# A change to a kernel

A Trainium2 kernel in Tile. Each change is traced through the code before it is run; then its result is given, and at the end why.

## The inputs

From the reference program:

~~~python
D_MODEL = 1024
BATCH = 1
SEQ = 256
DEPTH = 1
CONV_CH = 512
CONV_KERNEL = 31
ATTN_HEADS = 4
ATTN_HEAD_DIM = 64
ATTN_V_DIM = 2 * ATTN_HEAD_DIM
ATTN_WIDTH = ATTN_HEADS * ATTN_V_DIM
MIX_WIDTH = CONV_CH + ATTN_WIDTH
IN_COLS = 2 * CONV_CH + 3 * ATTN_WIDTH
N_EXPERTS = 32
TOP_K = 4
D_FF = D_MODEL
SWIGLU_LIMIT = 7.0
SWIGLU_ALPHA = 1.702
Q_BLOCK = 128
ROW_BLOCK = 256
N_MOD = 6
EPS = 1e-5
kernel_name = "hymba_conformer_diffattn_moe_adaln"
_drawn_inputs = setup_inputs
def setup_inputs(seed: int = 0) -> dict:
    key = jax.random.key(seed)
    ks = jax.random.split(key, 24)
    L, D, E = DEPTH, D_MODEL, N_EXPERTS
    n = lambda k, shape, s: jax.random.normal(k, shape, jnp.float32) * s
    return {
        "x": n(ks[0], (BATCH, SEQ, D), 1.0),
        "c": n(ks[1], (BATCH, D), 1.0),
        "w_ada": n(ks[2], (L, D, N_MOD * D), 0.5 * D ** -0.5),
        "b_ada": n(ks[3], (L, N_MOD * D), 0.02),
        "norm1_g": 1.0 + n(ks[4], (L, D), 0.02),
        "w_in": n(ks[5], (L, D, IN_COLS), D ** -0.5),
        "q_norm_g": 1.0 + n(ks[6], (L, ATTN_HEAD_DIM), 0.02),
        "k_norm_g": 1.0 + n(ks[7], (L, ATTN_HEAD_DIM), 0.02),
        "lambda_q1": n(ks[8], (L, ATTN_HEAD_DIM), 0.1),
        "lambda_k1": n(ks[9], (L, ATTN_HEAD_DIM), 0.1),
        "lambda_q2": n(ks[10], (L, ATTN_HEAD_DIM), 0.1),
        "lambda_k2": n(ks[11], (L, ATTN_HEAD_DIM), 0.1),
        "subln_g": 1.0 + n(ks[12], (L, ATTN_V_DIM), 0.02),
        "conv_w": n(ks[13], (L, CONV_KERNEL, CONV_CH), CONV_KERNEL ** -0.5),
        "conv_b": n(ks[14], (L, CONV_CH), 0.02),
        "conv_ln_g": 1.0 + n(ks[15], (L, CONV_CH), 0.02),
        "conv_ln_b": n(ks[16], (L, CONV_CH), 0.02),
        "w_out": n(ks[17], (L, MIX_WIDTH, D), MIX_WIDTH ** -0.5),
        "norm2_g": 1.0 + n(ks[18], (L, D), 0.02),
        "w_router": n(ks[19], (L, D, E), D ** -0.5),
        "b_router": n(ks[20], (L, E), 0.01),
        "w_gate_up": n(ks[21], (L, E, D, 2 * D_FF), D ** -0.5),
        "b_gate_up": n(ks[22], (L, E, 2 * D_FF), 0.02),
        "w_down": n(ks[23], (L, E, D_FF, D), D_FF ** -0.5),
        "b_down": n(jax.random.fold_in(key, 99), (L, E, D), 0.02),
    }
def setup_inputs(seed=0):
    import zlib
    import numpy as np
    out = dict(_drawn_inputs(seed))
    spreads = {}
    factors = {'norm1_g': 6.111,
     'q_norm_g': 8.0,
     'k_norm_g': 8.0,
     'lambda_q1': 3.524,
     'lambda_k1': 8.0,
     'lambda_q2': 8.0,
     'subln_g': 7.83,
     'conv_b': 8.0,
     'conv_ln_g': 8.0,
     'conv_ln_b': 8.0,
     'norm2_g': 3.878,
     'b_router': 4.593,
     'b_gate_up': 8.0,
     'b_down': 8.0}
    for name, (base, spread) in spreads.items():
        noise = np.random.default_rng([zlib.crc32(name.encode()), seed]).standard_normal(out[name].shape)
        drawn = base * np.exp(spread * noise) if base else spread * noise
        out[name] = __import__('jax').numpy.asarray(drawn.astype(out[name].dtype))
    for name, factor in factors.items():
        out[name] = (out[name] * factor).astype(out[name].dtype)
    return out
~~~

## The kernel

This version passes the check below. Parts that the changes do not touch are left out, as marked.

~~~python
import concourse.bass as bass
import concourse.tile as tile
from concourse import mybir
F32 = mybir.dt.float32
BF = mybir.dt.bfloat16
I32 = mybir.dt.int32
AF = mybir.ActivationFunctionType
OP = mybir.AluOpType
AX = mybir.AxisListType
ET = mybir.EngineType
PSUM = bass.MemoryType.PSUM
T = 256
NT = 2
KD = 8
NE = 32
EPS = 1e-5
LAM0 = 0.2
SLOPES = [2.0 ** (-2 * (h + 1)) for h in range(4)]
PC = {}
_n = 0
for _name, _w in (("c", 8), ("n1", 8), ("n2", 8), ("bada", 48), ("cw", 124), ("cb", 4), ("lg", 4), ("lb", 4),
                  ("qg", 1), ("kg", 1), ("sg", 1), ("lam", 256), ("br", 32), ("wr", 256)):
    PC[_name] = (_n, _n + _w)
    _n += _w
NPAR = _n
def hybrid_layer(tc, xT_d, par_d, ada_d, win_d, wout_d, bgu_d, bdn_d, wgu_d, wdn_d, out_d):
    nc = tc.nc
    V, A, G, TE = nc.vector, nc.scalar, nc.gpsimd, nc.tensor
    opened = []
    def pool(**kw):
        p = tc.tile_pool(reuse_waits="tile", **kw)
        r = p.__enter__()
        opened.append((r, p))
        return r
    def close(r):
# ... lines 36 to 42 stand in the diff
    nc.sync.dma_start(par, par_d)
    xT = cp.tile([128, KD, T], F32, name="xT")
    for i in range(2):
        nc.sync.dma_start(xT[:, 4 * i:4 * i + 4], xT_d[:, 4 * i:4 * i + 4])
    def pc(name, i=None, j=None):
        a, b = PC[name]
# ... lines 49 to 100 stand in the diff
    G.iota(dgrid, pattern=[[1, 128]], base=0, channel_multiplier=-1)
    iota = cp.tile([128, T], F32, name="iota")
# ... lines 103 to 113 stand in the diff
        y = t.bitcast(F32)
        for i in range(3):
            V.tensor_tensor(u, y, y, OP.mult)
            between()
            V.scalar_tensor_tensor(u, u, -0.5, m, op0=OP.mult, op1=OP.mult)
            between()
            V.scalar_tensor_tensor(r if i == 2 else y, u, 1.5, y, op0=OP.add, op1=OP.mult)
            between()
        return r
    order = tc.manual_schedule(engines={ET.PE, ET.DVE, ET.Activation, ET.SP, ET.Pool})
    order.__enter__()
    zero = mid.tile([128, 512], BF, name="zero")
    V.memset(zero, 0.0)
    identf = cp.tile([128, 128], F32, name="identf")
    V.tensor_scalar(identf, dgrid, 0.0, None, op0=OP.is_equal)
# ... lines 129 to 134 stand in the diff
        TE.matmul(pcr[i % 2], zero[:, 0:128], zero, start=True, stop=True)
    cs = mid.tile([128, KD], F32, name="cs")
    A.activation(cs, pc("c"), AF.Sigmoid)
    V.tensor_mul(cs, cs, pc("c"))
    crow = cp.tile([128, 1024], F32, name="crow")
    for h in range(2):
# ... lines 141 to 146 stand in the diff
            w = ADA[s, q][:, i * 1024:i * 1024 + 1024]
            V.scalar_tensor_tensor(w, w, 1.0, crow, op0=OP.mult, op1=OP.mult,
                                   accum_out=modT[:, s, 2 * q + i:2 * q + i + 1])
        if 1 not in halves:
            return
        m = modT[:, s, 2 * q:2 * q + 2]
        V.tensor_add(m, m, pc("bada", 8 * s + 2 * q, 8 * s + 2 * q + 2))
# ... lines 154 to 173 stand in the diff
                A.activation(hT[:, k], hT[:, k], AF.Identity, scale=a1[:, k:k + 1], bias=modT[:, 0, k:k + 1])
# ... lines 175 to 284 stand in the diff
        if t == 0:
            SQ[w] = mid.tile([128, NT, 8], F32, name=f"sq{w}")
        sq = early.tile([128, 512], F32, name="sqq")
        A.activation(sq, PQ[w, t], AF.Square)
        V.tensor_reduce(SQ[w][:, t], sq.rearrange("p (g i) -> p g i", i=64), axis=AX.X, op=OP.add)
    def head_norm(w):
        r = rms_scale(SQ[w].rearrange("p a b -> p (a b)"), 64, 16, f"q{w}")
        for t in range(NT):
            qn = early.tile([128, 8, 64], F32, name="qn", bufs=2)
            V.tensor_mul(qn, PQ[w, t].rearrange("p (g i) -> p g i", i=64),
                         r[:, 8 * t:8 * t + 8, None].to_broadcast([128, 8, 64]))
            PQ[w, t] = qn
    def head_turn(w, t):
        qn = PQ[w, t]
        tp = ps_s.tile([128, 4, 128], F32, name="pt", bufs=2)
# ... lines 300 to 347 stand in the diff
    def head_out(i, **kw):
        sq = early.tile([128, 4, 128], F32, name="sqq")
        A.activation(sq, PO[i], AF.Square)
        ss = mid.tile([128, 4], F32, name="sso", bufs=2)
        V.tensor_reduce(ss, sq, axis=AX.X, op=OP.add)
        ro = rms_scale(ss, 128, 4, f"o{i}", **kw)
        V.tensor_mul(osb[:, 4 * i:4 * i + 4], PO[i], ro[:, :, None].to_broadcast([128, 4, 128]))
    def head_mix(h):
        pt = ps_s.tile([128, NT, 128], F32, name="pt", bufs=2)
        for t in range(NT):
# ... lines 358 to 447 stand in the diff
            o = (k % 2) * 1024 + d * 128
            TE.matmul(po4[d // 2][:, d % 2], WO[i][k // 2][:, o:o + 128], mixT[:, 4 * i + k],
                      start=first and k == 0 and d % 2 == 0, stop=last and k == 3, skip_group_check=True)
# ... lines 451 to 472 stand in the diff
    rv = rms_scale(vs, 1, NT, "c")
    for d in range(2, 5):
        out_proj(d, 1, (2, 3))
    rbc = ps_s.tile([128, T], F32, name="pt", bufs=2)
    for t in range(NT):
        TE.transpose(rbc[:, t * 128:t * 128 + 128], rv[:, t:t + 1].to_broadcast([128, 128]), identf)
# ... lines 479 to 503 stand in the diff
        counter[0] += 1
        return pl.tile([128, 2048], F32, name="w")
    def wchunk(src):
        t = wtile()
        nc.sync.dma_start(t, src)
# ... lines 509 to 516 stand in the diff
    G.memset(ones1, 1.0)
    def residual(d):
        V.scalar_tensor_tensor(x2[:, d], po4[d // 2][:, d % 2], modT[:, 2, d:d + 1], xT[:, d],
                               op0=OP.mult, op1=OP.add)
        S2[d] = late.tile([128, T], F32, name="s2", bufs=2)
        A.activation(S2[d] if d else s2all, x2[:, d], AF.Square)
        if 0 < d < 7:
            G.tensor_tensor(s2all, s2all, S2[d], OP.add)
    def route(d):
        for t in range(NT):
            ts = slice(t * 128, t * 128 + 128)
            TE.matmul(pl[:, t], x2[:, d, ts], wr[:, d], start=d == 0 and t == 0, stop=d == KD - 1,
                      skip_group_check=True)
    def squares(s2, first):
        for t in range(NT):
            TE.matmul(ss2[:, t:t + 1], s2[:, t * 128:t * 128 + 128], ones1, start=first and t == 0, stop=not first,
                      skip_group_check=True)
    def turn_x(t, q):
        px = ps_s.tile([128, 4, 128], F32, name="pt", bufs=2)
        for i in range(4):
# ... lines 537 to 550 stand in the diff
        if d in (6, 7):
            turn_x(d - 6, 0)
    squares(s2all, True)
    route(KD - 1)
    squares(S2[7], False)
    for t in range(NT):
        turn_x(t, 1)
    warm = ps_s.tile([128, 512], F32, name="pt", bufs=2)
    for i in range(8):
        TE.matmul(warm, zero[:, 0:128], zero, start=True, stop=True)
    r2 = rms_scale(ss2, 1024, NT, "2")
    L = cp.tile([128, NT, NE], F32, name="L")
    m8 = cp.tile([128, NT, 8], F32, name="m8")
    mk = cp.tile([128, NT, NE], F32, name="mk")
    eq = mid.tile([128, NT, NE], F32, name="eq")
    need = mid.tile([128, NT], F32, name="need")
    cum = mid.tile([128, NT, NE], F32, name="cum")
    ge = cp.tile([128, NT, NE], F32, name="ge")
    nmx = cp.tile([128, NT], F32, name="nmx")
    gs = cp.tile([128, NT], F32, name="gs")
    mkb = mid.tile([128, NT, NE], BF, name="mkb")
    for t in range(NT):
        V.scalar_tensor_tensor(L[:, t], pl[:, t], r2[:, t:t + 1], rbias, op0=OP.mult, op1=OP.add)
    for t in range(NT):
        V.max(m8[:, t], L[:, t])
    fourth = m8[:, :, 3:4].to_broadcast([128, NT, NE])
    V.tensor_tensor(eq, L, fourth, OP.is_equal)
    V.tensor_tensor(mk, L, fourth, OP.is_gt)
    V.tensor_reduce(need, mk, axis=AX.X, op=OP.add, negate=True)
    for t in range(NT):
        V.tensor_tensor_scan(cum[:, t], eq[:, t], eq[:, t], 0.0, op0=OP.add, op1=OP.max)
    V.tensor_scalar(need, need, 4.0, None, op0=OP.add)
    for t in range(NT):
        V.scalar_tensor_tensor(eq[:, t], cum[:, t], need[:, t:t + 1], eq[:, t], op0=OP.is_le, op1=OP.mult)
    V.tensor_add(mkb, mk, eq)
    pp = ps_s.tile([128, 3, NE], F32, name="pt", bufs=2)
    TE.matmul(pp[:, 0], before, mkb[:, 0], start=True, stop=True)
    TE.matmul(pp[:, 1], onesb, mkb[:, 0], start=True, stop=False)
    TE.matmul(pp[:, 1], before, mkb[:, 1], start=False, stop=True)
    TE.matmul(pp[:, 2], onesb, mkb[:, 0], start=True, stop=False)
    TE.matmul(pp[:, 2], onesb, mkb[:, 1], start=False, stop=True)
    warm = ps_s.tile([128, 512], F32, name="pt", bufs=2)
    for i in range(6):
        TE.matmul(warm, zero[:, 0:128], zero, start=True, stop=True)
    V.tensor_add(mk, mk, eq)
    pos = cp.tile([128, NT, NE], F32, name="pos")
# ... lines 597 to 603 stand in the diff
        if k % 2:
            A.activation(dst, src, AF.Identity, scale=a2[:, k:k + 1], bias=sh2[:, k:k + 1])
        else:
            V.tensor_scalar(dst, src, a2[:, k:k + 1], sh2[:, k:k + 1], op0=OP.mult, op1=OP.add)
    def hots(es, name, weight):
        hot = wk.tile([128, NT, 2, 64], F32, name=name)
        for t in range(NT):
            for i, e in enumerate(es):
                V.tensor_scalar(hot[:, t, i], iota[:, 0:64], pos[:, t, e:e + 1], weight(t, e),
                                op0=OP.is_equal, op1=OP.mult)
        return hot.rearrange("p a b c -> p a (b c)")
    def gate_hots(es):
        return hots(es, "hotg", lambda t, e: ge[:, t, e:e + 1])
    def prep_hot(p):
        PP[p] = hots((2 * p, 2 * p + 1), "hot", lambda t, e: r2[:, t:t + 1])
        XG[p] = wk.tile([128, KD, 128], F32, name="xg", bufs=2)
    def gather(p, q, tag="misc"):
        px = ps_e.tile([128, 4, 128], F32, name=tag)
        for i in range(4):
            k = 4 * q + i
            for t in range(NT):
                TE.matmul(px[:, i], xtok[:, t, k * 128:k * 128 + 128], PP[p][:, t], start=t == 0, stop=t == NT - 1)
        return px
    def gathered(p, q, px):
        for i in range(4):
            affine(XG[p][:, 4 * q + i], px[:, i], 4 * q + i)
    def prep_s(p, hot, tag="pg"):
        px = ps_e.tile([128, NT, 128], F32, name=tag)
        for t in range(NT):
            TE.transpose(px[:, t], hot[:, t], identf)
        S[p] = wk.tile([128, NT, 128], F32, name="s", bufs=2)
        A.activation(S[p], px, AF.Copy)
    def scatter(p):
        for d in range(KD):
            TE.matmul(Y[d // 2][:, d % 2], O[p][:, d * 128:d * 128 + 128], S[p].rearrange("p a b -> p (a b)"),
                      start=False, stop=False, skip_group_check=True)
    def scatter_one(d):
        TE.matmul(Y[d // 2][:, d % 2], O[NE // 2 - 1][0:64, d * 128:d * 128 + 128],
                  S[NE // 2 - 1].rearrange("p a b -> p (a b)")[0:64], start=False, stop=False, skip_group_check=True)
    def bias(e, g, tag=None):
        P = ps_e.tile([128, 512], F32, name=tag or ("pg", "pu")[g])
        for n in range(2):
            o = g * 1024 + n * 512
            TE.matmul(P[64 * n:64 * n + 64], ehot[:, e:e + 1].to_broadcast([96, 64]), b3[:, o:o + 512],
                      start=True, stop=False)
        return P
    def gate_up(P, xg, W, between=None):
        for k in range(KD):
            if between:
                between(k)
            for n in range(2):
                o = (k % 2) * 1024 + n * 512
                TE.matmul(P[64 * n:64 * n + 64], xg[:, k], W[k // 2][:, o:o + 512], start=False, stop=k == KD - 1)
        return P
    def act_g(P, sg=None):
        gp = wk.tile([128, 512], F32, name="gp")
        V.tensor_scalar(gp, P, 7.0, None, op0=OP.min)
        if sg is None:
            sg = wk.tile([128, 512], F32, name="sg")
        A.activation(sg, gp, AF.Sigmoid, scale=1.702)
        V.tensor_mul(sg, gp, sg)
        return sg
    def act_u(P, sg, out=None):
        y = wk.tile([128, 512], F32, name="gp")
        V.tensor_scalar(y, P, -7.0, 7.0, op0=OP.max, op1=OP.min)
        out = y if out is None else out
        V.scalar_tensor_tensor(out, y, 1.0, sg, op0=OP.add, op1=OP.mult)
        return out
    def turn(y, yT=None):
        px = ps_e.tile([128, 4, 128], F32, name="pu")
        for j in range(4):
            TE.transpose(px[:, j], y[:, j * 128:j * 128 + 128], identf)
        if yT is None:
            yT = wk.tile([128, 4, 128], F32, name="yT")
        A.activation(yT[:, 0:2], px[:, 0:2], AF.Copy)
        V.tensor_copy(yT[:, 2:4], px[:, 2:4])
        return yT
    def down_part(W, f, n):
        if W is LAST:
# ... lines 683 to 685 left out
    def down(yT, W):
        P = ps_e.tile([128, 512], F32, name="pd")
        for f in range(8):
            for n in range(2):
                half, j = divmod(f, 4)
# ... lines 691 to 693 left out
    def extra_hot(e, b):
        hot = wk.tile([128, NT, 64], F32, name="hx")
        for t in range(NT):
            V.tensor_scalar(hot[:, t], iota[:, 64 * b:64 * b + 64], pos[:, t, e:e + 1], r2[:, t:t + 1],
                            op0=OP.is_equal, op1=OP.mult)
        return hot
    def extra_gate(e, b, W, hot):
        xg = more2.rearrange("p (k s) -> p k s", k=KD)
        for q, tag in enumerate(("misc", "pd")):
# ... lines 703 to 710 left out
        for t in range(NT):
            V.tensor_scalar(hg[:, t], iota[:, None, 64 * b:64 * b + 64].to_broadcast([128, 2, 64]),
                            pos[:, t, e:e + 1], ge[:, t, e:e + 1], op0=OP.is_equal, op1=OP.mult)
        act_g(gate_up(bias(e, 0), xg, W), more3)
        px = ps_e.tile([128, NT, 128], F32, name="misc")
        for t in range(NT):
            TE.transpose(px[:, t], more1[:, t * 128:t * 128 + 128], identf)
        A.activation(more1.rearrange("p (a b) -> p a b", a=NT), px, AF.Copy)
    def extra_up(e, W):
        xg = more2.rearrange("p (k s) -> p k s", k=KD)
        act_u(gate_up(bias(e, 1, "pg"), xg, W), more3, more3)
    def extra_down(W):
        P = down(turn(more3, more2.rearrange("p (a b) -> p a b", a=4)), W)
        V.tensor_copy(more2[0:64], P[0:64])
        A.activation(more2[64:128], P[64:128], AF.Copy)
        for d in range(KD):
            hs = slice(d // 4 * 64, d // 4 * 64 + 64)
            TE.matmul(Y[d // 2][:, d % 2], more2[hs, (d % 4) * 128:(d % 4) * 128 + 128], more1[hs],
                      start=False, stop=False, skip_group_check=True)
# ... lines 730 to 737 left out
    def expert_weights(e, again=False):
# ... lines 739 to 741 left out
        for n in range(2):
            for g in range(2):
# ... lines 744 to 747 left out
                LAST.append(t)
        return gu, LAST
    close(late)
    close(ps_s)
    close(mid)
    wk = pool(name="work", bufs=1, side="left")
    ps_y = pool(name="ps_y", bufs=1, space=PSUM, side="left")
    ps_e = pool(name="ps_e", bufs=1, space=PSUM, side="right")
# ... lines 756 to 763 left out
    PG = bias(0, 0)
    V.tensor_reduce(counts[:, NE:NE + 1], counts[:, :NE], axis=AX.X, op=OP.max)
    V.tensor_scalar(counts[:, NE + 1:], counts[:, NE - 1:NE], 64.0, counts[:, NE:NE + 1], op0=OP.add, op1=OP.max)
    V.tensor_copy(cnt, counts)
    V.tensor_scalar(nmx, m8[:, :, 0], -1.0, None, op0=OP.mult)
    for t in range(NT):
        A.activation(ge[:, t], L[:, t], AF.Exp, bias=nmx[:, t:t + 1])
    V.tensor_mul(ge, ge, mk)
    V.tensor_reduce(gs, ge, axis=AX.X, op=OP.add)
    V.reciprocal(gs, gs)
    V.tensor_mul(ge, ge, gs[:, :, None].to_broadcast([128, NT, NE]))
# ... lines 775 to 777 left out
    def turn_gates(k):
        if k == 6:
            pgt = ps_e.tile([128, T], F32, name="pu")
            for t in range(NT):
                TE.transpose(pgt[0:32, t * 128:t * 128 + 128], ge[:, t], identf)
            V.tensor_copy(gT, pgt[0:32])
    for e in range(NE):
        p, i = divmod(e, 2)
        W, D = expert_weights(e)
        xg = XG[p][:, :, 64 * i:64 * i + 64]
        hx = extra_hot(e, 1)
        sg = act_g(gate_up(PG, xg, W[0:4], None if e else turn_gates))
# ... lines 790 to 814 left out
        if e == 0:
            for d in range(KD):
                TE.matmul(Y[d // 2][:, d % 2], bdn[:, d * 128:d * 128 + 128], gT, start=d % 2 == 0, stop=False,
                          skip_group_check=True)
        if last:
            break
        PG = bias(e + 1, 0)
# ... lines 822 to 859 left out
    with tc.If(late_n > 128):
        for j in range(4):
            TE.matmul(Y[j].rearrange("p a b -> p (a b)"), nil[:, 0:128], nil, start=True, stop=False,
                      skip_group_check=True)
# ... lines 864 to 866 left out
    with tc.If(most_n > 128):
        for e in range(NE):
            n = count(e, every)
            with tc.If(n > 128):
                W, D = expert_weights(e, True)
# ... lines 872 to 880 left out
def kernel(**inputs):
# ... lines 882 to 916 left out
    args = [nc.dram_tensor(k, v.shape, mybir.dt.from_np(v.dtype), kind="ExternalInput").ap()
            for k, v in arrays.items()]
    args.append(nc.dram_tensor("out_0_dram", (128, 8, 256), F32, kind="ExternalOutput").ap())
# ... lines 920 to 924 left out
~~~

## The check

Each version is built for the chip and then run in the instruction-level simulator with its race detector on. The run must end, and the outputs must be finite and agree with the reference within bounds. A version can fail by a data race, a semaphore race, a deadlock, NaN or inf, wrong values, a read of memory that it has not written, or a refusal by the build. The simulator fills memory that was never written with NaN and refuses most reads of bytes that still belong to an earlier tile. Tile gives a tile its slot at its first write; tiles of one tag take their slots in the order in which the code first writes them, while other ready work may be reordered; a deadlock over slots is found when the kernel is built.

## Change 1, to the kernel above

~~~diff
--- before.py
+++ after.py
@@ -36,7 +36,8 @@
         i = [j for j, (a, _) in enumerate(opened) if a is r][0]
         opened.pop(i)[1].__exit__(None, None, None)
     cp = pool(name="keep", bufs=1, side="left")
-    ringA = pool(name="ringA", bufs=12, side="left")
+    ringA = pool(name="ringA", bufs=8, side="left")
+    ringW = pool(name="ringW", bufs=4, side="left")
     mid = pool(name="mid", bufs=1, side="left")
     early = pool(name="early", bufs=1, side="right")
     par = mid.tile([128, NPAR], F32, name="par")
@@ -49,52 +50,44 @@
         if i is None:
             return par[:, a:b]
         return par[:, a + i:a + (i + 1 if j is None else j)]
-    def chunk(src):
-        t = ringA.tile([128, 2048], F32, name="w")
+    def chunk(src, pl=ringA):
+        t = pl.tile([128, 2048], F32, name="w")
         nc.sync.dma_start(t, src)
         return t
     ADA, WI, WO = {}, {}, {}
-    def mod_product(i):
-        w = ADA[5, i // 2][:, i % 2 * 1024:i % 2 * 1024 + 1024]
-        G.tensor_mul(w, w, crow)
-    def mod_sum(i):
-        w = ADA[5, i // 2][:, i % 2 * 1024:i % 2 * 1024 + 1024]
-        A.activation(w, w, AF.Copy, accum_out=modT[:, 5, i:i + 1])
     def load_ada(s, q):
         ADA[s, q] = chunk(ada_d[s, q])
     pad = early.tile([128, 4, T + 30], F32, name="pad")
     acc = early.tile([128, 4, T], F32, name="acc")
     mean512 = early.tile([128, 128], F32, name="mean512")
     lp = early.tile([128, 2, 64], F32, name="lp")
-    hT = early.tile([128, KD, T], F32, name="hT")
-    pre1 = early.tile([128, T], F32, name="prod", bufs=5)
-    rest = early.tile([128, T], F32, name="rest")
+    sq1 = early.tile([128, KD, T], F32, name="hT")
+    qT = early.tile([128, 4, T], F32, name="qT")
+    kT = early.tile([128, 4, T], F32, name="kT")
+    alibi = early.tile([128, 4, NT, T], BF, name="alibi")
+    bgu = early.tile([NE, 2048], F32, name="s8")
+    vt = early.tile([128, NT, 512], F32, name="vt")
     b3m = early.tile([NE, 2048], BF, name="osb")
     dist = early.tile([128, NT, T], F32, name="sqq")
-    vt = early.tile([128, NT, 512], F32, name="vt")
-    kT = early.tile([128, 4, T], F32, name="kT")
-    bgu = early.tile([NE, 2048], F32, name="s8")
-    sq1 = early.tile([128, KD, T], F32, name="qz")
-    alibi = early.tile([128, 4, NT, T], BF, name="alibi")
     for q in range(4):
         load_ada(1, q)
         load_ada(0, q)
         WI[0, q] = chunk(win_d[q])
         if q == 0:
             nc.sync.dma_start(bgu, bgu_d)
-    for w in range(3):
+    for w in range(2):
         for c in range(2):
             WI[1 + w, c] = chunk(win_d[4 + 2 * w + c])
-        if w < 2:
-            load_ada(4, 2 * w)
-            load_ada(4, 2 * w + 1)
-        if w == 1:
-            load_ada(3, 0)
-            load_ada(3, 1)
-    for s, q in [(3, 2), (3, 3)] + [(2, q) for q in range(4)]:
-        load_ada(s, q)
+    for q in range(4):
+        load_ada(4, q)
+    for c in range(2):
+        WI[3, c] = chunk(win_d[8 + c])
+    diags = [ringW.tile([128, 2048], F32, name="w") for i in range(2)]
+    for s in (3, 2):
+        for q in range(4):
+            load_ada(s, q)
     for i in (1, 0):
-        WO[i] = [chunk(wout_d[i, c]) for c in range(2)]
+        WO[i] = [chunk(wout_d[i, c], ringW) for c in range(2)]
     for q in range(4):
         load_ada(5, q)
     dgrid = mid.tile([128, 128], I32, name="dgrid")
@@ -103,11 +96,9 @@
     G.iota(iota, pattern=[[1, T]], base=1, channel_multiplier=0, allow_small_or_imprecise_dtypes=True)
     G.iota(dist, pattern=[[-128, NT], [1, T]], base=0, channel_multiplier=-1,
            allow_small_or_imprecise_dtypes=True)
-    def rms_scale(ss, n, width, tag, pl=None, between=lambda: None, pre=None, **kw):
-        names = ["prod"] * 4 if pl else [x + tag for x in ("rm", "rr", "rsi", "rsu")]
-        m, r, t, u = [pre if i == 0 and pre is not None else (pl or (cp if tag == "2" and i == 1 else mid)).tile([128, width], I32 if i == 2 else F32,
-                                                                         name=x, **kw)
-                      for i, x in enumerate(names)]
+    def rms_scale(ss, n, width, tag, between=lambda: None):
+        m, r, t, u = [(cp if tag == "2" and i == 1 else mid).tile([128, width], I32 if i == 2 else F32, name=x + tag)
+                      for i, x in enumerate(("rm", "rr", "rsi", "rsu"))]
         V.tensor_scalar(m, ss, 1.0 / n, EPS, op0=OP.mult, op1=OP.add)
         between()
         V.tensor_scalar(t, m.bitcast(I32), -0.5, 1597463007.0, op0=OP.mult, op1=OP.add)
@@ -129,6 +120,10 @@
     V.memset(mean512, 1.0 / 512)
     V.memset(pad[:, :, 0:15], 0.0)
     V.memset(pad[:, :, 15 + T:], 0.0)
+    quad = mid.tile([128, 1], F32, name="quad")
+    V.memset(quad, 0.0)
+    for i in range(4):
+        V.memset(quad[32 * i:32 * i + 1], 1.0)
     ps_c = pool(name="ps_c", bufs=1, space=PSUM, side="right")
     pcr = [ps_c.tile([128, 512], F32, name=f"cr{i}") for i in range(2)]
     for i in range(8):
@@ -141,6 +136,8 @@
         for k in range(4):
             TE.transpose(pcr[h][:, k * 128:k * 128 + 128], cs[:, 4 * h + k:4 * h + k + 1].to_broadcast([128, 128]),
                          identf)
+    for h in range(2):
+        A.activation(crow[:, 512 * h:512 * h + 512], pcr[h], AF.Copy)
     modT = cp.tile([128, 6, KD], F32, name="modT")
     def mod(s, q, halves=(0, 1)):
         for i in halves:
@@ -154,20 +151,30 @@
     for q in range(4):
         part = slice(2 * q, 2 * q + 2)
         A.activation(sq1[:, part], xT[:, part], AF.Square)
-    for h in range(2):
-        A.activation(crow[:, 512 * h:512 * h + 512], pcr[h], AF.Copy)
-    ss1 = ps_c.tile([128, T], F32, name="rb")
+    ssr = ps_c.tile([128, T], F32, name="ss")
     for k in range(KD):
-        TE.matmul(ss1, mean512, sq1[:, k], start=k == 0, stop=k == KD - 1)
-    r1 = rms_scale(ss1, 2, T, "1", early, pre=pre1, bufs=5)
-    pcv = [ps_c.tile([128, 2, T], F32, name=f"cv{j}") for j in range(4)]
+        g = k % 4 * 32
+        TE.matmul(ssr[g:g + 32], mean512[:, 0:32], sq1[:, k], start=k < 4, stop=k > 3)
+    ssrow = mid.tile([128, T], F32, name="ssrow")
+    A.activation(ssrow, ssr, AF.Copy)
+    ss1 = ps_c.tile([128, NT], F32, name="ss")
+    for t in range(NT):
+        TE.matmul(ss1[:, t:t + 1], ssrow[:, t * 128:t * 128 + 128], quad, start=True, stop=True)
     a1 = mid.tile([128, KD], F32, name="a1")
     def scale1(q):
         ks = slice(2 * q, 2 * q + 2)
         V.scalar_tensor_tensor(a1[:, ks], modT[:, 1, ks], 1.0, pc("n1", 2 * q, 2 * q + 2), op0=OP.add, op1=OP.mult)
+    mod(1, 0)
+    scale1(0)
+    r1 = rms_scale(ss1, 2, NT, "1")
+    mod(0, 0)
+    rb = ps_c.tile([128, T], F32, name="rb")
+    for t in range(NT):
+        TE.transpose(rb[:, t * 128:t * 128 + 128], r1[:, t:t + 1].to_broadcast([128, 128]), identf)
+    hT = early.tile([128, KD, T], F32, name="hT")
     def norm_x(q):
         ks = slice(2 * q, 2 * q + 2)
-        G.tensor_mul(hT[:, ks], xT[:, ks], r1[:, None, :].to_broadcast([128, 2, T]))
+        V.tensor_mul(hT[:, ks], xT[:, ks], rb[:, None, :].to_broadcast([128, 2, T]))
     def make_h(q):
         for k in range(2 * q, 2 * q + 2):
             if k % 2:
@@ -175,110 +182,111 @@
             else:
                 V.tensor_scalar(hT[:, k], hT[:, k], a1[:, k:k + 1], modT[:, 0, k:k + 1],
                                 op0=OP.mult, op1=OP.add)
-    def conv_in(q, j, g):
-        for kk in range(2):
-            k = 2 * q + kk
-            o = kk * 1024 + g * 512 + j * 128
-            TE.matmul(pcv[j][:, g], WI[0, q][:, o:o + 128], hT[:, k], start=k == 0 and g == 0,
-                      stop=k == KD - 1, skip_group_check=True)
-    qz = early.tile([128, 2, 4, T], F32, name="qz")
-    norm_x(0)
-    norm_x(1)
-    G.memset(qz, 0.0)
-    norm_x(2)
-    norm_x(3)
-    CUT = 28
-    slow = [(2, i) for i in range(5)]
-    for i in range(31):
-        slow += [(3, i)] + [(2, i + 5)] * (i < 26)
-    slow += [(1, i) for i in range(CUT)]
-    fast = [(j, i) for i in range(31) for j in (1, 0) if j == 0 or i >= CUT]
-    def tap(j, i):
-        return pad[:, j, i:i + T], pc("cw", 31 * j + i)
-    def slow_taps(n):
-        for _ in range(min(n, len(slow))):
-            j, i = slow.pop(0)
-            x, w = tap(j, i)
+    pcv = [ps_c.tile([128, 2, T], F32, name=f"cv{j}") for j in range(4)]
+    def conv_in(q, j):
+        for g in range(2):
+            for kk in range(2):
+                k = 2 * q + kk
+                o = kk * 1024 + g * 512 + j * 128
+                TE.matmul(pcv[j][:, g], WI[0, q][:, o:o + 128], hT[:, k], start=k == 0 and g == 0,
+                          stop=k == KD - 1, skip_group_check=True)
+    JS = (2, 3, 1, 0)
+    todo = [(j, i) for j in JS[:3] for i in range(31)]
+    dtodo, ptodo = list(range(31)), list(range(31))
+    def taps(n):
+        for _ in range(min(n, len(todo))):
+            j, i = todo.pop(0)
+            x, w = pad[:, j, i:i + T], pc("cw", 31 * j + i)
             if i == 0:
-                A.activation(acc[:, j], x, AF.Identity, scale=w, bias=pc("cb", j))
+                V.tensor_scalar(acc[:, j], x, w, pc("cb", j), op0=OP.mult, op1=OP.add)
             else:
-                prod = early.tile([128, T], F32, name="prod", bufs=5)
-                A.activation(prod, x, AF.Copy, scale=w)
-                G.tensor_tensor(acc[:, j], acc[:, j], prod, OP.add)
-    def fast_taps(n):
-        for _ in range(min(n, len(fast))):
-            j, i = fast.pop(0)
-            x, w = tap(j, i)
-            if j == 0 and i == 0:
-                V.tensor_scalar(acc[:, 0], x, w, pc("cb", 0), op0=OP.mult, op1=OP.add)
-            elif i == CUT and j == 1:
-                V.tensor_scalar(rest, x, w, None, op0=OP.mult)
-            else:
-                a = acc[:, 0] if j == 0 else rest
-                V.scalar_tensor_tensor(a, x, w, a, op0=OP.mult, op1=OP.add)
+                V.scalar_tensor_tensor(acc[:, j], x, w, acc[:, j], op0=OP.mult, op1=OP.add)
+    def diag(i):
+        return diags[i // 16][:, i % 16 * 128:i % 16 * 128 + 128]
+    def make_diags(n):
+        for _ in range(min(n, len(dtodo))):
+            i = dtodo.pop(0)
+            A.activation(diag(i), identf, AF.Copy, scale=pc("cw", i))
+    CV = []
+    def pe_taps(n):
+        if not CV:
+            CV.append(ps_s.tile([128, T], F32, name="pc"))
+        for _ in range(min(n, len(ptodo))):
+            i = ptodo.pop(0)
+            TE.matmul(CV[0], diag(i), pad[:, 0, i:i + T], start=i == 0, stop=i == 30)
     tiny = mid.tile([128, 1], F32, name="tiny")
     def table(f):
         A.activation(tiny, identf[:, 0:1], f)
-    for q in range(4):
+    b3 = cp.tile([96, 2048], BF, name="b3")
+    identb = mid.tile([128, 128], BF, name="identb")
+    before = mid.tile([128, 128], BF, name="before")
+    onesb = mid.tile([128, 128], BF, name="onesb")
+    ehot = cp.tile([96, NE], BF, name="ehot")
+    eh = early.tile([96, 3, NE], F32, name="eh")
+    lam = mid.tile([128, 2], F32, name="lam")
+    gq8 = mid.tile([128, 1], F32, name="gq8")
+    sg8 = mid.tile([128, 1], F32, name="sg8")
+    norm_x(0)
+    make_h(0)
+    A.activation(b3[0:32], bgu, AF.Copy)
+    A.activation(dist, dist, AF.Abs)
+    V.tensor_sub(bgu, bgu, b3[0:32])
+    norm_x(1)
+    V.tensor_scalar(identb, dgrid, 0.0, None, op0=OP.is_equal)
+    V.tensor_scalar(before, dgrid, 0.0, None, op0=OP.is_gt)
+    V.memset(onesb, 1.0)
+    for j in JS:
+        conv_in(0, j)
+    mod(1, 1)
+    scale1(1)
+    mod(0, 1)
+    make_h(1)
+    A.activation(b3m, bgu, AF.Copy)
+    for h in range(2):
+        A.activation(alibi[:, h], dist, AF.Copy, scale=-SLOPES[h])
+    norm_x(2)
+    norm_x(3)
+    V.tensor_sub(bgu, bgu, b3m)
+    for j in JS:
+        conv_in(1, j)
+    for q in (2, 3):
         mod(1, q)
         scale1(q)
         mod(0, q)
         make_h(q)
-        if q == 3:
+        if q == 2:
+            A.activation(b3[32:64], b3m, AF.Copy)
+            A.activation(b3[64:96], bgu, AF.Copy)
+            for h in range(2, 4):
+                A.activation(alibi[:, h], dist, AF.Copy, scale=-SLOPES[h])
+            for i in range(3):
+                V.tensor_scalar(eh[:, i], dgrid[:96, :NE], -32.0 * i, None, op0=OP.is_equal)
+            V.tensor_add(eh[:, 0], eh[:, 0], eh[:, 1])
+            V.tensor_add(ehot, eh[:, 0], eh[:, 2])
+            for i in range(2):
+                V.tensor_mul(lp[:, i], pc("lam", 128 * i, 128 * i + 64), pc("lam", 128 * i + 64, 128 * i + 128))
+            V.tensor_reduce(lam, lp, axis=AX.X, op=OP.add)
+            make_diags(12)
+            V.tensor_scalar(gq8, pc("qg"), 0.125, None, op0=OP.mult)
+            V.tensor_scalar(sg8, pc("sg"), 1.0 - LAM0, None, op0=OP.mult)
+        else:
             table(AF.Sigmoid)
-        for j in (2, 3, 1, 0):
-            for g in range(2):
-                conv_in(q, j, g)
+        for j in JS:
+            conv_in(q, j)
             if q == 3:
                 sg = early.tile([128, T], F32, name="sg", bufs=3)
                 A.activation(sg, pcv[j][:, 1], AF.Sigmoid)
                 V.tensor_mul(pad[:, j, 15:15 + T], pcv[j][:, 0], sg)
-                slow_taps((5, 6, 0, 0)[(2, 3, 1, 0).index(j)])
-        if q == 0:
-            b3 = cp.tile([96, 2048], BF, name="b3")
-            A.activation(b3[0:32], bgu, AF.Copy)
-            G.tensor_tensor(bgu, bgu, b3[0:32], OP.subtract)
-            identb = mid.tile([128, 128], BF, name="identb")
-            V.tensor_scalar(identb, dgrid, 0.0, None, op0=OP.is_equal)
-            before = mid.tile([128, 128], BF, name="before")
-            V.tensor_scalar(before, dgrid, 0.0, None, op0=OP.is_gt)
-            onesb = mid.tile([128, 128], BF, name="onesb")
-            V.memset(onesb, 1.0)
-            A.activation(dist, dist, AF.Abs)
-            for h in range(2):
-                A.activation(alibi[:, h], dist, AF.Copy, scale=-SLOPES[h])
-        if q == 1:
-            A.activation(b3m, bgu, AF.Copy)
-            G.tensor_tensor(bgu, bgu, b3m, OP.subtract)
-            A.activation(b3[32:64], b3m, AF.Copy)
-            for h in range(2, 4):
-                A.activation(alibi[:, h], dist, AF.Copy, scale=-SLOPES[h])
-            ehot = cp.tile([96, NE], BF, name="ehot")
-            eh = early.tile([96, 3, NE], F32, name="eh")
-            for i in range(3):
-                V.tensor_scalar(eh[:, i], dgrid[:96, :NE], -32.0 * i, None, op0=OP.is_equal)
-            V.tensor_add(eh[:, 0], eh[:, 0], eh[:, 1])
-            V.tensor_add(ehot, eh[:, 0], eh[:, 2])
-            lam = mid.tile([128, 2], F32, name="lam")
-            for i in range(2):
-                V.tensor_mul(lp[:, i], pc("lam", 128 * i, 128 * i + 64), pc("lam", 128 * i + 64, 128 * i + 128))
-            V.tensor_reduce(lam, lp, axis=AX.X, op=OP.add)
-            gq8 = mid.tile([128, 1], F32, name="gq8")
-            V.tensor_scalar(gq8, pc("qg"), 0.125, None, op0=OP.mult)
-            sg8 = mid.tile([128, 1], F32, name="sg8")
-            V.tensor_scalar(sg8, pc("sg"), 1.0 - LAM0, None, op0=OP.mult)
-        if q == 2:
-            A.activation(b3[64:96], bgu, AF.Copy)
+                taps(4)
     close(ps_c)
     ps_s = pool(name="ps_s", bufs=1, space=PSUM, side="right")
     mixT = mid.tile([128, KD, T], F32, name="mixT")
     pall = early.tile([128, 8, T], F32, name="s8")
     osb = early.tile([128, 8, 128], F32, name="osb")
     PQ, SQ = {}, {}
-    def proj(w, t, ks=range(KD)):
-        if ks[0] == 0:
-            PQ[w, t] = ps_s.tile([128, 512], F32, name="pq", bufs=4)
-        for k in ks:
+    def proj(w, t):
+        PQ[w, t] = ps_s.tile([128, 512], F32, name="pq", bufs=4)
+        for k in range(KD):
             TE.matmul(PQ[w, t], hT[:, k, t * 128:t * 128 + 128],
                       WI[1 + w, k // 4][:, (k % 4) * 512:(k % 4) * 512 + 512], start=k == 0, stop=k == KD - 1)
     def head_squares(w, t):
@@ -300,48 +308,48 @@
         for h in range(4):
             TE.transpose(tp[:, h], qn[:, 2 * h:2 * h + 2].rearrange("p a b -> p (a b)"), identf)
         ts = slice(t * 128, t * 128 + 128)
-        if w == 0:
-            A.activation(qz[0:64, 0, :, ts], tp[0:64], AF.Copy, scale=gq8[0:64])
-            A.activation(qz[64:128, 1, :, ts], tp[64:128], AF.Copy, scale=gq8[64:128])
-        else:
-            A.activation(kT[:, :, ts], tp, AF.Copy, scale=pc("kg"))
+        A.activation((qT, kT)[w][:, :, ts], tp, AF.Copy, scale=(gq8, pc("kg"))[w])
     SC, SM = {}, {}
-    def scores(u):
-        h, t = divmod(u, 2)
-        SC[u] = sp = ps_s.tile([128, 2, T], F32, name="pq", bufs=4)
+    def scores(h):
+        SC[h] = sp = [ps_s.tile([128, NT, T], F32, name="pq", bufs=4) for c in range(2)]
+        for t in range(NT):
+            for c in range(2):
+                cs_ = slice(64 * c, 64 * c + 64)
+                TE.matmul(sp[c][:, t], qT[cs_, h, t * 128:t * 128 + 128], kT[cs_, h], start=t == 0, stop=False,
+                          skip_group_check=True)
         for c in range(2):
-            TE.matmul(sp[:, c], qz[:, c, h, t * 128:t * 128 + 128], kT[:, h], start=c == 0, stop=False,
-                      skip_group_check=True)
-        TE.matmul(sp, identb, alibi[:, h, t, None, :].to_broadcast([128, 2, T]), start=False, stop=True,
-                  skip_group_check=True)
-    def softmax(u):
-        sp = SC.pop(u)
-        nm = early.tile([128, 2], F32, name="nm", bufs=2)
-        V.tensor_reduce(nm, sp, axis=AX.X, op=OP.max, negate=True)
-        p1 = early.tile([128, T], F32, name="sg", bufs=3)
-        sm = early.tile([128, 2], F32, name="smx", bufs=3)
+            TE.matmul(sp[c], identb, alibi[:, h], start=False, stop=True, skip_group_check=True)
+    def softmax(h):
+        sp = SC.pop(h)
+        nm = early.tile([128, 2, NT], F32, name="nm", bufs=2)
         for c in range(2):
-            A.activation(pall[:, u] if c == 0 else p1, sp[:, c], AF.Exp, bias=nm[:, c:c + 1],
-                         accum_out=sm[:, c:c + 1])
-        SM[u] = p1, sm
-    def sums(u):
-        p1, sm = SM[u]
+            V.tensor_reduce(nm[:, c], sp[c], axis=AX.X, op=OP.max, negate=True)
+        p1 = early.tile([128, NT, T], F32, name="p1", bufs=2)
+        sm = early.tile([128, 2, NT], F32, name="smx", bufs=2)
+        for c in range(2):
+            for t in range(NT):
+                A.activation(p1[:, t] if c else pall[:, 2 * h + t], sp[c][:, t], AF.Exp, bias=nm[:, c, t:t + 1],
+                             accum_out=sm[:, c, t:t + 1])
+        SM[h] = p1, sm
+    def difference(h):
+        p1, sm = SM.pop(h)
         V.reciprocal(sm, sm)
-        V.tensor_mul(sm[:, 1:2], sm[:, 1:2], nlam)
-    def difference(u):
-        p1, sm = SM.pop(u)
-        V.tensor_scalar(pall[:, u], pall[:, u], sm[:, 0:1], None, op0=OP.mult)
-        V.scalar_tensor_tensor(pall[:, u], p1, sm[:, 1:2], pall[:, u], op0=OP.mult, op1=OP.add)
+        V.tensor_mul(sm[:, 1], sm[:, 1], nlam.to_broadcast([128, NT]))
+        for t in range(NT):
+            p0 = pall[:, 2 * h + t]
+            V.tensor_scalar(p0, p0, sm[:, 0, t:t + 1], None, op0=OP.mult)
+            V.scalar_tensor_tensor(p0, p1[:, t], sm[:, 1, t:t + 1], p0, op0=OP.mult, op1=OP.add)
     PO = {}
-    def turn_p(u):
-        pt = ps_s.tile([128, NT, 128], F32, name="pt", bufs=2)
-        for kt in range(NT):
-            TE.transpose(pt[:, kt], pall[:, u, kt * 128:kt * 128 + 128], identf)
-        A.activation(pall[:, u], pt.rearrange("p a b -> p (a b)"), AF.Copy)
+    def turn_p(h):
+        for u in (2 * h, 2 * h + 1):
+            pt = ps_s.tile([128, NT, 128], F32, name="pt", bufs=2)
+            for kt in range(NT):
+                TE.transpose(pt[:, kt], pall[:, u, kt * 128:kt * 128 + 128], identf)
+            A.activation(pall[:, u], pt.rearrange("p a b -> p (a b)"), AF.Copy)
     def attend(u):
         h = u // 2
         if u % 4 == 0:
-            PO[u // 4] = ps_s.tile([128, 4, 128], F32, name="po", bufs=2)
+            PO[u // 4] = ps_s.tile([128, 4, 128], F32, name="po")
         po = PO[u // 4][:, u % 4]
         for kt in range(NT):
             TE.matmul(po, pall[:, u, kt * 128:kt * 128 + 128], vt[:, kt, h * 128:h * 128 + 128], start=kt == 0, stop=kt == NT - 1)
@@ -358,90 +366,72 @@
             TE.transpose(pt[:, t], osb[:, 2 * h + t], identf)
         A.activation(mixT[:, 4 + h], pt.rearrange("p a b -> p (a b)"), AF.Copy, scale=sg8)
     proj(0, 0)
-    slow_taps(9)
-    fast_taps(16)
+    taps(12)
+    make_diags(8)
     head_squares(0, 0)
     proj(0, 1)
-    slow_taps(10)
+    taps(14)
+    make_diags(11)
+    head_squares(0, 1)
+    proj(1, 0)
+    head_norm(0)
     mod(4, 0)
-    mod(4, 1)
-    head_squares(0, 1)
-    head_norm(0)
-    proj(1, 0)
-    slow_taps(10)
-    mod(4, 2)
     head_squares(1, 0)
+    proj(1, 1)
+    for q in range(1, 4):
+        mod(4, q)
+    taps(4)
     head_turn(0, 0)
     head_turn(0, 1)
-    proj(1, 1)
-    slow_taps(9)
-    mod(4, 3)
-    mod(3, 0)
-    mod(3, 1, [0])
     head_squares(1, 1)
-    head_norm(1)
-    proj(2, 0)
     A.activation(lam, lam, AF.Exp)
     nlam = mid.tile([128, 1], F32, name="nlam")
     V.tensor_sub(nlam, lam[:, 1:2], lam[:, 0:1])
     V.tensor_scalar(nlam, nlam, -LAM0, None, op0=OP.add)
-    slow_taps(10)
-    mod(3, 1, [1])
-    mod(3, 2)
+    proj(2, 0)
+    head_norm(1)
+    mod(3, 0)
+    mod(3, 1)
     head_turn(1, 0)
     head_turn(1, 1)
     A.activation(vt[:, 0], PQ[2, 0], AF.Copy)
-    for u in range(8):
-        scores(u)
-        if u == 7:
-            proj(2, 1, [7])
-            A.activation(vt[:, 1], PQ[2, 1], AF.Copy)
-        softmax(u)
-        if u > 0:
-            sums(u - 1)
-        if u > 1:
-            difference(u - 2)
-        if u < 7:
-            proj(2, 1, [u])
-        if u > 2:
-            turn_p(u - 3)
-        slow_taps(3 if u < 3 else 2)
-        if u in (1, 3):
-            mod(3, 3, [u // 2])
-        elif u:
-            fast_taps(1)
-    sh2 = modT[:, 3]
-    rbias = mid.tile([128, NE], F32, name="rbias")
-    sb = ps_s.tile([128, NE], F32, name="po", bufs=2)
-    for k in range(KD):
-        TE.matmul(sb, sh2[:, k:k + 1].to_broadcast([128, 128]), pc("wr", 32 * k, 32 * k + 32),
-                  start=k == 0, stop=k == KD - 1)
+    scores(0)
+    proj(2, 1)
+    taps(8)
+    softmax(0)
+    A.activation(vt[:, 1], PQ[2, 1], AF.Copy)
+    scores(1)
+    taps(8)
+    difference(0)
+    pe_taps(8)
+    softmax(1)
+    turn_p(0)
+    taps(6)
+    difference(1)
+    scores(2)
+    pe_taps(8)
+    turn_p(1)
+    softmax(2)
     for u in range(4):
         attend(u)
-    sums(7)
-    difference(6)
-    turn_p(5)
-    difference(7)
-    V.tensor_add(rbias, sb, pc("br"))
-    turn_p(6)
+    taps(6)
+    difference(2)
+    scores(3)
+    pe_taps(8)
+    turn_p(2)
+    softmax(3)
     head_out(0)
-    slow_taps(2)
-    turn_p(7)
-    mod(2, 0, [0])
-    slow_taps(4)
+    difference(3)
+    pe_taps(7)
+    A.activation(acc[:, 0], CV[0], AF.Identity, bias=pc("cb", 0))
+    turn_p(3)
+    taps(93)
     for u in range(4, 8):
         attend(u)
-    head_out(1, between=lambda: fast_taps(1))
-    fast_taps(62)
-    warm = ps_s.tile([128, 512], F32, name="pq", bufs=4)
-    for i in range(10):
-        TE.matmul(warm, zero[:, 0:128], zero, start=True, stop=True)
     for h in range(2):
         head_mix(h)
-    slow_taps(93)
+    head_out(1)
     table(AF.Sigmoid)
-    for i in range(6):
-        mod_product(i)
     po4 = [ps_s.tile([128, 2, T], F32, name="pq", bufs=4) for i in range(4)]
     def out_proj(d, i, ks, first=False, last=False):
         for k in ks:
@@ -451,22 +441,22 @@
     a2 = cp.tile([128, KD], F32, name="a2")
     for d in range(KD):
         out_proj(d, 1, (0, 1), True)
-    V.tensor_add(acc[:, 1], acc[:, 1], rest)
-    mod(2, 0, [1])
-    mu = ps_s.tile([128, T], F32, name="po", bufs=2)
-    for j in (2, 3, 0, 1):
-        TE.matmul(mu, mean512, acc[:, j], start=j == 2, stop=j == 1)
+    mu = ps_s.tile([128, T], F32, name="pc")
+    for j in JS:
+        TE.matmul(mu, mean512, acc[:, j], start=j == JS[0], stop=j == JS[-1])
     for h in (2, 3):
         head_mix(h)
+    mod(3, 2)
     V.tensor_sub(acc, acc, mu[:, None, :].to_broadcast([128, 4, T]))
     sqc = early.tile([128, 4, T + 30], F32, name="pad")
     A.activation(sqc[:, :, :T], acc, AF.Square)
-    for i in range(4):
-        mod_sum(i)
-    mod(2, 1)
+    V.scalar_tensor_tensor(a2, modT[:, 4], 1.0, pc("n2"), op0=OP.add, op1=OP.mult)
+    wr = mid.tile([128, KD, NE], F32, name="wr")
+    V.tensor_mul(wr, pc("wr").rearrange("p (k e) -> p k e", e=NE), a2[:, :, None].to_broadcast([128, KD, NE]))
+    mod(2, 0)
     for d in range(2):
         out_proj(d, 1, (2, 3))
-    vs = ps_s.tile([128, 2], F32, name="po", bufs=2)
+    vs = ps_s.tile([128, 2], F32, name="po")
     for t in range(NT):
         for j in range(4):
             TE.matmul(vs[:, t:t + 1], sqc[:, j, t * 128:t * 128 + 128], mean512[:, 0:1], start=j == 0, stop=j == 3)
@@ -479,25 +469,24 @@
     for j in range(4):
         V.tensor_mul(acc[:, j], acc[:, j], rbc)
         A.activation(sqc[:, j, :T], acc[:, j], AF.Sigmoid, scale=pc("lg", j), bias=pc("lb", j))
-        if j % 2:
-            G.tensor_scalar(acc[:, j], acc[:, j], pc("lg", j), pc("lb", j), op0=OP.mult, op1=OP.add)
+        V.tensor_scalar(acc[:, j], acc[:, j], pc("lg", j), pc("lb", j), op0=OP.mult, op1=OP.add)
     for j in range(4):
-        if j % 2 == 0:
-            V.tensor_scalar(acc[:, j], acc[:, j], pc("lg", j), pc("lb", j), op0=OP.mult, op1=OP.add)
         V.tensor_mul(mixT[:, j], acc[:, j], sqc[:, j, :T])
-    mod_product(6)
-    mod_product(7)
-    mod_sum(4)
-    mod_sum(5)
     for d in range(5, KD):
         out_proj(d, 1, (2, 3))
-    V.scalar_tensor_tensor(a2, modT[:, 4], 1.0, pc("n2"), op0=OP.add, op1=OP.mult)
-    wr = mid.tile([128, KD, NE], F32, name="wr")
-    V.tensor_mul(wr, pc("wr").rearrange("p (k e) -> p k e", e=NE), a2[:, :, None].to_broadcast([128, KD, NE]))
+    mod(2, 1)
+    mod(3, 3)
+    sh2 = modT[:, 3]
+    rbias = mid.tile([128, NE], F32, name="rbias")
+    sb = ps_s.tile([128, NE], F32, name="pc")
+    for k in range(KD):
+        TE.matmul(sb, sh2[:, k:k + 1].to_broadcast([128, 128]), pc("wr", 32 * k, 32 * k + 32),
+                  start=k == 0, stop=k == KD - 1)
+    V.tensor_add(rbias, sb, pc("br"))
     close(early)
     ringB = pool(name="ringB", bufs=7, side="right")
     late = pool(name="late", bufs=1, side="right")
-    pattern = [ringB] * 7 + [ringA] * 12
+    pattern = [ringA] * 8 + [ringB] * 7 + [ringW] * 4
     counter = [0]
     def wtile():
         pl = pattern[(counter[0]) % len(pattern)]
@@ -509,8 +498,8 @@
         return t
     x2 = xT
     xtok = cp.tile([128, NT, 1024], F32, name="xtok")
-    ss2 = ps_s.tile([128, 2], F32, name="po", bufs=2)
-    pl = ps_s.tile([128, NT, NE], F32, name="po", bufs=2)
+    ss2 = ps_s.tile([128, 2], F32, name="po")
+    pl = ps_s.tile([128, NT, NE], F32, name="pc")
     S2 = {}
     s2all = late.tile([128, T], F32, name="s2all")
     ones1 = late.tile([128, 1], F32, name="ones1")
@@ -537,14 +526,12 @@
             TE.transpose(px[:, i], x2[:, 4 * q + i, t * 128:t * 128 + 128], identf)
         A.activation(xtok[:, t, q * 512:q * 512 + 512], px.rearrange("p a b -> p (a b)"), AF.Copy)
     before_d = None
-    MODS = {0: (2, 2), 2: (2, 3, [0]), 1: (2, 3, [1])}
-    for d in (0, 2, 1, 3, 4, 6, 5, 7):
+    MODS = {0: (2, 2), 1: (2, 3), 3: (5, 0), 4: (5, 1), 6: (5, 2), 5: (5, 3)}
+    for d in (0, 1, 2, 3, 4, 6, 5, 7):
         out_proj(d, 0, range(4), last=True)
         residual(d)
         if d in MODS:
             mod(*MODS[d])
-        if d in (3, 4):
-            mod_sum(d + 3)
         if before_d is not None:
             route(before_d)
         before_d = d
@@ -597,7 +584,6 @@
     V.scalar_tensor_tensor(pos, pp[:, 0:2], 1.0, mk, op0=OP.add, op1=OP.mult)
     counts = cp.tile([1, NE + 2], F32, name="counts")
     V.tensor_copy(counts[:, :NE], pp[0:1, 2])
-    V.tensor_add(modT[:, 5], modT[:, 5], pc("bada", 40, 48))
     cnt = cp.tile([1, NE + 2], I32, name="cnt")
     XG, S, O, PP = {}, {}, {}, {}
     def affine(dst, src, k):
~~~

### Trace

1. The hunks in diff order.
   - Pools: `ringA` goes from 12 to 8 bufs, and a new `ringW` has 4 bufs. Both hold [128, 2048] F32 tiles under tag "w".
   - Loads: `chunk` takes a pool. The ADA and WI loads are reordered. `diags` makes two `ringW` tiles, and the `WO` chunks move to `ringW`. In `early`, tags `prod`, `rest` and `qz` go, and `qT` comes.
   - `rms_scale` loses `pl`, `pre` and `**kw`.
   - `quad` is new. `crow` is copied earlier. The row sum goes through `ssr`, `ssrow`, `ss1` (PSUM tag "ss") and `rb`.
   - `norm_x` moves to VectorE and reads PSUM.
   - Conv: three channel groups go through `taps`. Group 0 goes through `make_diags` (ScalarE) and `pe_taps` (TensorE, PSUM tag "pc").
   - Attention: scores are per head on `qT`/`kT`, `p1` is new, and "po" has 1 buf.
   - Tail: the mod calls move, modulation 5 goes through `mod`, `mu`, `sb` and `pl` use "pc", the weight pattern has three pools, and the late `bada` add is gone.

2. Sum of squares. `TE.matmul(ssr[g:g + 32], mean512[:, 0:32], sq1[:, k], start=k < 4, stop=k > 3)` has k=0 → g=0 start, k=3 → g=96 start, k=4 → g=0 accumulate, and k=7 → g=96 stop. Does a later start wipe an open group in the same bank? The Trainium skill's PSUM page says that a first matmul clears the bank only in the quadrants it writes. The four groups are in four quadrants, so each keeps its bits. `quad` is 1 at partitions 0, 32, 64 and 96, so `ss1` is the sum over 512, and `rms_scale(ss1, 2, NT, "1")` divides by 2, giving 1/1024. This is closed.

3. `ssr` and `ss1` share the one slot of "ss". `ss1` is written after `A.activation(ssrow, ssr, AF.Copy)` in the code and depends on it. The second start in `ss1` clears bits but not data, and column 0 is already complete. This is closed.

4. PSUM banks. `ps_c` has cr0, cr1, ss, rb and cv0 to cv3, which is 8. `ps_s` has pq 4, pt 2, po 1 and pc 1, which is 8. Both fit.

5. Tag "pq" with four slots. The first four tiles are PQ[0,0], PQ[0,1], PQ[1,0] and PQ[1,1]. `proj(2, 0)` comes after `head_norm(0)`, which frees two. `scores(0)` comes after `head_norm(1)` and takes two, and `proj(2, 1)` takes the fourth. `scores(1)` comes after `softmax(0)` and the copy to `vt[:, 1]`. `scores(2)` follows `softmax(1)`, and `scores(3)` follows `softmax(2)`. `po4` follows `softmax(3)`. Every release stands earlier in the code than its taker.

6. Tap counts. `make_diags` runs 12 + 8 + 11 = 31. `pe_taps` runs 8 + 8 + 8 + 7 = 31. `taps` runs 4 × 4, then 12, 14, 4, 8, 8, 6 and 6, which is 74, and `taps(93)` takes the last 19. Each tap's diagonal is made before its matmul in code order. Index 16 begins the second tile, and index 30 ends at column 1920, which is inside 2048.

7. `ringA` with eight slots. Loads 1 to 12 are the q groups, 13 to 16 are WI[1] and WI[2], 17 to 20 are ADA[4], 21 and 22 are WI[3], 23 to 30 are ADA[3] and ADA[2], and 31 to 34 are ADA[5]. Load 9 (WI[0,2]) needs load 1, which `mod(1, 0)` frees early. Loads 21 and 22 need two of 13 to 20, and `proj(0, ...)` frees 13 and 14 before `proj(2, 0)` reads 21. Loads 23 to 30 fill eight slots once 1 to 22 are done, and `proj(2, 1)` finishes those. The `WO` loads come after load 30 on the SP queue. This ring alone makes progress.

8. `ringW` with four slots. The code makes the tiles here:
   `diags = [ringW.tile([128, 2048], F32, name="w") for i in range(2)]`
   and after it, `WO[i] = [chunk(wout_d[i, c], ringW) for c in range(2)]` for i = 1, 0. That is six tiles of tag "w" for four slots. Do the two `diags` hold slots 0 and 1 because `tile()` was called first? A slot is given at the first write, not at `tile()`. The first writes in code order are the four `nc.sync.dma_start(t, src)` of WO[1][0], WO[1][1], WO[0][0] and WO[0][1]. The first write of `diags[0]` is `A.activation(diag(i), identf, AF.Copy, scale=pc("cw", i))` in `make_diags(12)` at q == 2, long after those lines.

9. The order of first writes inside a tag is fixed to code order, so the four WO tiles take all four slots. `diags[0]` is the fifth tile and needs a WO tile to be released. Could the scheduler run the diagonals first, since SP reaches the WO loads late? The order within the tag forbids it, even while the slots stand empty.

10. What releases a WO tile? The earliest reader is `out_proj(d, 1, (0, 1), True)`, which reads WO[1][0]. It stands after `pe_taps(8)` on TensorE. The engines PE, DVE, Activation, SP and Pool are under `tc.manual_schedule`, so they keep the written order. `pe_taps` reads `diag(0)`, whose writer is the blocked ScalarE copy. `out_proj` also reads `mixT`, written by ScalarE copies in `head_mix`, behind `make_diags(12)` in ScalarE's order.

11. The cycle is: the `diag(0)` copy waits for a WO tile's release; the release waits for `out_proj`; `out_proj` waits for `mixT` from ScalarE and sits behind `pe_taps` on TensorE; both wait for the `diag(0)` copy. No WO reader stands outside this cycle, since the WO[0] readers come later still. The cycle does not depend on timing.

12. The remaining places. The softmax scale `nlam.to_broadcast([128, NT])` matches `sm[:, 1]`. `acc[:, 0]` is written from `CV[0]` before `mu` takes "pc", and `mu`, `sb` and `pl` then follow one another with their readers between. `mod(5, q)` adds `bada` itself, so the dropped final add loses nothing. The `hT` slot is rewritten after the `ssr` matmuls have read `sq1`. In `early`, qT and p1 bring less than qz, prod and rest free. No earlier fault shows.

13. Weighing. Numerics, PSUM banks, tap counts and `ringA` all close. The `ringW` cycle of steps 8 to 11 is certain on every schedule that keeps first-write order, and slot allocation finds it while the kernel is built, before any value is computed. The forecast is a deadlock over slots, with `diags` waiting for `WO` and `WO` waiting for work behind `diags`.

Verdict before the run: it deadlocks (chance of passing: 6 in 100).

### Result

The version deadlocked.

~~~text
DeadlockException: Deadlock detected!
Tile w_126 (needed by I-127, InstDMACopy from kernel.py::55) is waiting for a slot of tag 'w' (without tag= or offset=, a tile's tag is its name) of pool 'ringA' (bufs=8); all of that tag's slots are held by w_110, w_112, w_114, w_116, w_118, w_120, w_122, w_124.
Tile w_132 (needed by I-351, InstActivation from kernel.py::209) is waiting for a slot of tag 'w' (without tag= or offset=, a tile's tag is its name) of pool 'ringW' (bufs=4); all of that tag's slots are held by w_150, w_152, w_154, w_156.
If the tiles on a line above must be live at the same time, raise bufs= for their tag or give some of them another tag.
  line 906, in kernel: with tile.TileContext(nc) as tc:
~~~

## Trying a fix

Steps 8 to 11 found it: w_132 is `diags[0]`, I-351 its first ScalarE copy, and w_150 to w_156 the four `WO` tiles. The `ringA` line is fallout: w_126, `ADA[4, 3]`, waits behind w_110, `WI[0, 3]`. Both `diags` need first writes ahead of the `WO` loads.

~~~diff
--- before.py
+++ after.py
@@ -84,4 +84,6 @@
         WI[3, c] = chunk(win_d[8 + c])
     diags = [ringW.tile([128, 2048], F32, name="w") for i in range(2)]
+    for i in range(2):
+        V.memset(diags[i][:, 0:1], 0.0)
     for s in (3, 2):
         for q in range(4):
~~~

The memsets give `diags` two slots before the `WO` loads, and `WO[1]` takes the other two. `WO[0]` waits for `pe_taps`, which reads neither `WO` nor `ADA[5]`; those loads follow on SP and have later readers. Each cleared column is rewritten before its matmul, and no space is added. The remaining risk is a later fault in left-out lines, such as the expert loads, which the build never reached; that leaves passing likely. Chance of passing: 85 in 100.

The patched version passed the check.

The pass confirms that early first writes of both `diags` break the cycle; the patched version was not run on a chip. "Both `diags` need first writes ahead of the `WO` loads" asks too much: ahead of `WO[0]` suffices. The patch cures the fault. It gives up the early `WO[0]` loads, which now wait for `pe_taps` to release `diags`. That the `ADA[5]` loads follow them on SP holds only in code order: they need no `ringW` slot, and loads written before `order.__enter__()` may be reordered. Six bufs in `ringW` would also do, for 16 KiB more per partition, if that fits.

## Why change 1 failed

The deciding rule is that a tile gets its slot at its first write, and that first writes within a tag keep code order. It comes from the stated check, and the message agrees with it. Before the change nothing could close this cycle: the kernel had no `diags`, and its WO tiles were in `ringA`.

On a chip. The build stops while the instructions are being ordered, so no program exists and nothing reaches a chip.

The trace in hindsight. The forecast was right, and by the real cause. Step 8 decided it, by counting six tiles for four slots and asking which are written first; steps 9 to 11 closed the cycle. The message lists the WO tiles as holders while an earlier load, I-127, is still waiting. A tile gets its slot at its first write, so the WO loads had been placed ahead of I-127; they stand before `order.__enter__()`, where ready work may be reordered. So step 7's sentence that they come after load 30 on the SP queue, and step 9's premise that SP reaches them late while the slots stand empty, hold only in code order. The cycle is the same either way. Step 7 cleared `ringA` only when taken alone, and that stands: its line in the message follows from the ScalarE block. The patched version keeps the row sum, bank layout, tap counts and `ringA` order of steps 2 to 7, so its pass supports those closures.

To carry over. When a tag has more tiles than slots, list the first writes in code order and check that each tile beyond the slots can get one whose holder's last use does not depend on that tile.
